# A change to a kernel

A Trainium2 kernel in raw Bass. Each change is traced through the code before it is run; then its result is given, and at the end why.

## The inputs

From the reference program:

~~~python
D_MODEL = 1024
BATCH = 1
SEQ = 256
DEPTH = 2
MEM_LEN = 256
EPS = 1e-6
SB_HEADS = 8
SB_HEAD_DIM = 64
SB_WIDTH = SB_HEADS * SB_HEAD_DIM
SB_BLOCK = 128
GLA_HEADS = 4
GLA_DK = 64
GLA_DV = 128
GLA_KW = GLA_HEADS * GLA_DK
GLA_VW = GLA_HEADS * GLA_DV
GLA_GATE_RANK = 16
GLA_GATE_TAU = 16.0
GLA_CHUNK = 64
CA_HEADS = 4
CA_HEAD_DIM = 128
CA_WIDTH = CA_HEADS * CA_HEAD_DIM
N_BRANCH = 3
IN_SPLITS = (SB_WIDTH, SB_WIDTH, SB_WIDTH, GLA_KW, GLA_KW, GLA_VW, GLA_GATE_RANK, GLA_VW, CA_WIDTH, N_BRANCH * D_MODEL)
IN_WIDTH = 3 * SB_WIDTH + 2 * GLA_KW + 2 * GLA_VW + GLA_GATE_RANK + CA_WIDTH + N_BRANCH * D_MODEL
D_FF = 2816
N_EXPERTS = 8
TOP_K = 2
D_FF_EXPERT = 3584
N_DENSE = (DEPTH + 1) // 2
N_MOE = DEPTH // 2
kernel_name = 'hybrid_sb_gla_memxattn_moe_trunk'
_drawn_inputs = setup_inputs
def setup_inputs(seed: int = 0) -> dict:
    key = jax.random.key(seed)
    ks = jax.random.split(key, 24)
    f32 = jnp.float32
    L = DEPTH
    def nrm(k, shape, fan_in):
        return jax.random.normal(k, shape, f32) * (fan_in ** -0.5)
    def gain(k, shape):
        return 1.0 + 0.1 * jax.random.normal(k, shape, f32)
    return {
        'x': jax.random.normal(ks[0], (BATCH, SEQ, D_MODEL), f32),
        'mem': jax.random.normal(ks[1], (BATCH, MEM_LEN, D_MODEL), f32),
        'mix_norm_g': gain(ks[2], (L, D_MODEL)),
        'w_in': nrm(ks[3], (L, D_MODEL, IN_WIDTH), D_MODEL),
        'sb_q_g': gain(ks[4], (L, SB_HEAD_DIM)),
        'sb_k_g': gain(ks[5], (L, SB_HEAD_DIM)),
        'gla_a_up': nrm(ks[6], (L, GLA_GATE_RANK, GLA_KW), GLA_GATE_RANK),
        'gla_a_b': 0.1 * jax.random.normal(ks[7], (L, GLA_KW), f32),
        'gla_o_g': gain(ks[8], (L, GLA_DV)),
        'ca_q_g': gain(ks[9], (L, CA_HEAD_DIM)),
        'ca_k_g': gain(ks[10], (L, CA_HEAD_DIM)),
        'mem_norm_g': gain(ks[11], (L, D_MODEL)),
        'w_mem_kv': nrm(ks[12], (L, D_MODEL, 2 * CA_WIDTH), D_MODEL),
        'w_br_sb': nrm(ks[13], (L, SB_WIDTH, D_MODEL), SB_WIDTH),
        'w_br_gla': nrm(ks[14], (L, GLA_VW, D_MODEL), GLA_VW),
        'w_br_ca': nrm(ks[15], (L, CA_WIDTH, D_MODEL), CA_WIDTH),
        'w_out': nrm(ks[16], (L, D_MODEL, D_MODEL), D_MODEL),
        'ffn_norm_g': gain(ks[17], (L, D_MODEL)),
        'ff_w_gate_up': nrm(ks[18], (N_DENSE, D_MODEL, 2 * D_FF), D_MODEL),
        'ff_w_down': nrm(ks[19], (N_DENSE, D_FF, D_MODEL), D_FF),
        'moe_w_router': nrm(ks[20], (N_MOE, D_MODEL, N_EXPERTS), D_MODEL),
        'moe_w_gate_up': nrm(ks[21], (N_MOE, N_EXPERTS, D_MODEL, 2 * D_FF_EXPERT), D_MODEL),
        'moe_w_down': nrm(ks[22], (N_MOE, N_EXPERTS, D_FF_EXPERT, D_MODEL), D_FF_EXPERT),
    }
def setup_inputs(seed=0):
    import zlib
    import numpy as np
    out = dict(_drawn_inputs(seed))
    spreads = {}
    factors = {'ca_q_g': 2.844}
    for name, (base, spread) in spreads.items():
        noise = np.random.default_rng([zlib.crc32(name.encode()), seed]).standard_normal(out[name].shape)
        drawn = base * np.exp(spread * noise) if base else spread * noise
        out[name] = __import__('jax').numpy.asarray(drawn.astype(out[name].dtype))
    for name, factor in factors.items():
        out[name] = (out[name] * factor).astype(out[name].dtype)
    return out
~~~

## The kernel

This version passes the check below. Parts that the changes do not touch are left out, as marked.

~~~python
from contextlib import ExitStack
import concourse.bass as bass
from concourse import mybir
F32 = mybir.dt.float32
F32R = mybir.dt.float32r
I32 = mybir.dt.int32
U32 = mybir.dt.uint32
ALU = mybir.AluOpType
ACT = mybir.ActivationFunctionType
AX = mybir.AxisListType
P = 128
SEQ, DM, MEM = 256, 1024, 256
NT = SEQ // P
KT = DM // P
LAYERS = 2
EPS = 1e-6
BW = 512
SB_HEADS, SB_DH = 8, 64
GLA_HEADS, GLA_DK, GLA_DV, GLA_CHUNK, GATE_RANK, GATE_TAU = 4, 64, 128, 64, 16, 16.0
CA_HEADS, CA_DH = 4, 128
BRANCHES = 3
D_FF, EXPERTS, D_EXP = 2816, 8, 3584
# ... lines 23 to 28 left out
RAW, SPLIT = 5, 5
AHEAD = SPLIT - 1
CA_DELAY = 6
# ... lines 32 to 38 stand in the diff
STEP = [(c, min(DM, D_EXP - c)) for c in range(0, D_EXP, DM)]
STEPS = len(STEP)
GU = [KT * w // EXP_SLAB for _, w in STEP]
DN = [w // P * DM // EXP_SLAB for _, w in STEP]
# ... lines 43 to 49 stand in the diff
SLOTS = EXPERTS + OVER
TURNS = 4
BIAS = 32
GAINS = 16 * LAYERS * 9
class Product:
    def __init__(self, name, layer, kind, lhs, slabs, width, banks, taker):
# ... lines 56 to 60 left out
        elif name == "ff_down":
# ... lines 62 to 68 left out
def product_table(w_in, w_mem_kv, w_br, w_out, ff_gu, ff_down, w_router):
# ... lines 70 to 72 left out
        p.first = sum(len(q.slabs) for q in table)
        p.end = p.first + len(slabs)
        p.before = [q for q in table if q.banks & banks][-3:]
# ... lines 76 to 80 left out
    def cols(name, layer, w, c, width, lhs, taker, pair=None):
# ... lines 82 to 116 left out
def trunk(nc, x_in, mem_in, mix_norm_g, w_in, sb_q_g, sb_k_g, gla_a_up, gla_a_b, gla_o_g, ca_q_g,
# ... lines 118 to 122 left out
    PRE = len(flat)
# ... lines 124 to 126 left out
    with ExitStack() as ctx:
        def sb(name, shape, dt=F32):
            return ctx.enter_context(nc.sbuf_tensor(name, shape, dt))
        def sem(name):
            return ctx.enter_context(nc.semaphore(name))
# ... lines 132 to 137 left out
        half = sb("half", [P, 16])
# ... lines 139 to 145 left out
        slot_i = sb("slot_i", [1, 1 + EXPERTS + OVER], I32)
        topu = sb("topu", [P, NT, EXPERTS], U32)
        token_of = sb("token_of", [P, 1], I32)
        with ExitStack() as trunk_only:
            def early(name, shape, dt=F32):
                return trunk_only.enter_context(nc.sbuf_tensor(name, shape, dt))
# ... lines 152 to 169 left out
            xt0 = early("xt0", [P, 2, KT, SEQ], F32R)
            r1 = early("r1", [P, 8192], F32R)
            a_up = early("a_up", [BIAS + 1, LAYERS, GLA_HEADS * GLA_DK])
        exp_raw_a = sb("exp_raw_a", [P, 10, EXP_SLAB])
        hs = sb("hs", [P, DM])
        exp_hi = sb("exp_hi", [P, EXP_RING, EXP_SLAB], F32R)
# ... lines 176 to 182 stand in the diff
        hts_end = sb("hts_end", [P, 2, HT_END, P], F32R)
        sel = sb("sel", [P, NT, P])
        selT = sb("selT", [P, SEQ], F32R)
        small = sb("small", [P, 1024])
        fold = sb("fold", [P, P], F32R)
        ysp = hts[:, :, :, :].rearrange("p s k c -> p s (k c)")
        xt1 = r1[:, 0:4096].rearrange("p (s k t) -> p s k t", s=2, k=KT)
# ... lines 190 to 220 left out
        E = EXPERTS
# ... lines 222 to 230 left out
        count, key, rank, cap, few = (sm(240 + 8 * i, E) for i in range(5))
# ... lines 232 to 235 left out
        pa = ctx.enter_context(nc.psum_tensor("pa", [P, 4 * BW], F32))
        ps = ctx.enter_context(nc.psum_tensor("ps", [P, 4 * BW], F32))
        raw_ready = [sem(f"raw_ready{i}") for i in range(RAW)]
        hi_ready, lo_ready, slab_used = sem("hi_ready"), sem("lo_ready"), sem("slab_used")
        taken = {"act": sem("act_took"), "dve": sem("dve_took"), "rows": sem("tile_took")}
        tile_done = sem("tile_done")
        side_ready, side_free = sem("side_ready"), sem("side_free")
        first_tile = [sem("mem_tile0_loaded"), sem("mem_tile1_loaded")]
        mem_reloaded = sem("mem_reloaded")
        x_loaded, gain_loaded, gains_loaded = (sem(n) for n in (
            "x_loaded", "gain_loaded", "gains_loaded"))
        consts = sem("consts")
        norm_sq, norm_ms, norm_rs, norm_done = (sem(f"norm_{n}") for n in ("sq", "ms", "rs", "done"))
        turn_ready, turn_hi, turn_lo = sem("turn_ready"), sem("turn_hi"), sem("turn_lo")
        head_ms, head_rs, head_scaled, head_done = (sem(f"head_{n}") for n in (
            "ms", "rs", "scaled", "done"))
        sb_sp, sb_uu, sb_um, sb_min, sb_exp, sb_wm, sb_hi = (sem(f"sb_{n}") for n in (
            "softplus", "u", "u_masked", "arg", "weight", "weight_masked", "hi"))
        gla_lg, gla_la, gla_exp, gla_dec, gla_sc, gla_zero, gla_mask, gla_state, \
            gla_o, gla_scaled, gla_hi = (sem(f"gla_{n}") for n in (
                "lg", "la", "exp", "dec", "scores", "zero", "masked", "states", "o",
                "scaled", "hi"))
        ca_max, ca_exp, ca_scaled, ca_pt, ca_ptv, ca_hi = (sem(f"ca_{n}") for n in (
            "max", "exp", "scaled", "pT_act", "pT_dve", "hi"))
        branch_lo = sem("branch_lo")
        merge_step = sem("merge_step")
        ff_h, ff_hi, ff_lo = (sem(f"ff_{n}") for n in ("h", "hi", "lo"))
        act_step, dve_step, pool_step = sem("act_step"), sem("dve_step"), sem("pool_step")
        r_const, r_assign, r_wd, r_table = (sem(f"route_{n}") for n in (
            "consts", "assigned", "weights", "table"))
        h_stored = sem("h_stored")
# ... lines 267 to 274 stand in the diff
        more_ready = [sem(f"more_ready{i}") for i in range(EXP_RAW)]
        def raw_slot(j):
            return w_raw[:, j % RAW, :]
        exp_slots = [exp_raw_a[:, n, :] for n in range(7)] + [exp_raw_b[:, 3, :]] \
            + [exp_raw_a[:, n, :] for n in (8, 9, 7)] + [exp_raw_b[:, n, :] for n in (1, 2, 0)]
        W_RAW_SLOT, GATES_SLOT, XT_SLOT, HN_SLOT = 8, 10, 11, 13
        assert len(exp_slots) == EXP_RAW
# ... lines 282 to 287 left out
        def in_order(side_work, product, alone):
            waiting = []
            def side():
                while waiting:
                    try:
                        next(waiting[0][1])
# ... lines 294 to 296 left out
            def finish(name=None):
                while waiting and (name is None or any(n == name for n, _ in waiting)):
                    side()
            alone["start"]()
            for p in table:
# ... lines 302 to 313 left out
                elif p is last_down:
                    waiting.append(("memory", alone["memory"](p.layer + 1)))
# ... lines 316 to 373 left out
        def _(sp):
            for t in range(NT):
                sp.dma_start(hn[:, t, :], memory_in[:, t, :]).then_inc(first_tile[t], 16)
            for s, src in enumerate(flat):
                if s == 2:
                    sp.dma_start(xs[:, :, :], tokens).then_inc(x_loaded, 16)
                if s >= RAW:
                    sp.wait_ge(lo_ready, s - RAW + 1)
                dst = raw_slot(s)[:, 0:sizes[s]]
# ... lines 383 to 395 stand in the diff
                        sp.wait_ge(norm_done, NT * (3 * LAYERS))
                    if j == XT_SLOT:
                        sp.wait_ge(slab_used, PRE)
                    if j == HN_SLOT:
                        sp.wait_ge(gathered, 1)
                        sp.wait_ge(h_stored, 16)
                    dst = exp_slots[j % EXP_RAW].rearrange("p (k n) -> p k n", k=n)
                    sp.dma_start(dst, src).then_inc(more_ready[j % EXP_RAW], 16)
                    j += 1
                def cols(c, w):
                    n = EXP_SLAB // w
                    for k in range(0, KT, n):
                        load(gate_up[bass.ds(e, 1), :, k:k + n, c:c + w]
                             .rearrange("e p k n -> p (e k) n"), n)
                def rows(s):
                    c, w = STEP[s]
                    n = EXP_SLAB // DM
                    for k in range(c // P, (c + w) // P, n):
                        load(down[bass.ds(e, 1), :, k:k + n, :].rearrange("e p k n -> p (e k) n"),
                             n)
                for s, (c, w) in enumerate(STEP):
                    cols(c, w)
                    cols(D_EXP + c, w)
                    if s > 0:
# ... lines 420 to 431 stand in the diff
            sp.wait_ge(stored, NT * 16)
        @block.gpsimd
        def _(pool):
# ... lines 435 to 623 left out
            slots = pool.value_load(slot_i[0:1, 0:1], min_val=EXPERTS, max_val=SLOTS)
# ... lines 625 to 627 left out
        def _(act):
# ... lines 629 to 634 left out
            def split(s):
                act.wait_ge(raw_ready[s % RAW], 16 * (s // RAW + 1))
                if s >= SPLIT:
                    act.wait_ge(slab_used, s - SPLIT + 1)
                n = sizes[s]
                act.activation(w_hi[:, s % SPLIT, 0:n], raw_slot(s)[:, 0:n], ACT.Copy)\
                    .then_inc(hi_ready, 1)
# ... lines 642 to 657 left out
            def turned(dst, banks, t):
# ... lines 659 to 661 left out
                act.activation(dst[:, 0, :, t * P:(t + 1) * P],
                               banks[:, t * DM:(t + 1) * DM].rearrange("p (k t) -> p k t", k=KT),
                               ACT.Copy).then_inc(turn_hi, 1)
# ... lines 665 to 691 left out
            def ffn_norm(l):
                last = l == LAYERS - 1
# ... lines 694 to 708 left out
            def bank(p, t):
# ... lines 710 to 713 left out
            def product(p, side, finish):
# ... lines 715 to 720 left out
                act.wait_ge(slab_used, p.end)
# ... lines 722 to 760 left out
            def sb_work(l):
                for c in range(SB_HEADS // 2):
# ... lines 763 to 778 left out
                    act.activation(ot[0][:, 0, c, :], ps[:, 0:SEQ], ACT.Copy).then_inc(sb_hi, 1)
                    yield
            def gla_work(l):
# ... lines 782 to 809 left out
                for par in range(2):
                    src = ps[:, par * BW:(par + 1) * BW].rearrange("p (b t d) -> p t b d", b=2, t=NT)
# ... lines 812 to 819 left out
                for t in range(NT):
                    act.activation(ot[1][:, 0, :, t * P:(t + 1) * P],
                                   ps[:, t * BW:(t + 1) * BW].rearrange("p (h t) -> p h t", h=4),
                                   ACT.Copy, scale=head_gains[:, l, 2:3]).then_inc(gla_hi, 1)
                yield
            def ca_work(l):
# ... lines 826 to 840 left out
                act.activation(pT[:, 0, :, :].rearrange("p h t -> p (h t)"), ps[:, 0:2 * BW],
                               ACT.Copy).then_inc(ca_pt, 1)
# ... lines 843 to 845 left out
                act.activation(ot[0][:, 0, :, :].rearrange("p h t -> p (h t)"), ps[:, 0:2 * BW],
                               ACT.Copy).then_inc(ca_hi, 1)
                yield
            blocks = 0
            def ff_work(width, k0):
# ... lines 851 to 854 left out
                for t in range(NT):
                    act.activation(ht[:, 0, k0:k0 + n, t * P:(t + 1) * P],
                                   ps[:, t * BW:t * BW + width].rearrange("p (k t) -> p k t", k=n),
                                   ACT.Copy).then_inc(ff_hi, 1)
                yield
            def side_work(p):
                l = p.layer
                for name in side_names(p):
                    yield name, (head_work() if name == "head" else sb_work(l) if name == "sb"
                                 else gla_work(l) if name == "gla" else ca_work(l) if name == "ca"
                                 else ff_work(p.width, hidden_tile(p)))
            in_order(side_work, product, {"start": start, "memory": memory, "x_norm": x_norm,
                                          "x_turn": x_turn, "ffn_tokens": ffn_norm})
# ... lines 868 to 892 stand in the diff
                at = i * EXP_SLABS
                used = 0
                def uses(n):
# ... lines 896 to 902 stand in the diff
                    act.wait_ge(low_folded, folds + (2 * s + up))
                    act.activation(low_part[:, 0:w], pa[:, up * DM:up * DM + w], ACT.Copy)\
                        .then_inc(low_ready, 1)
                def silu(s):
                    w = STEP[s][1]
                    if few:
                        act.wait_ge(low_folded, folds + (2 * s + 1))
                    else:
                        act.wait_ge(slab_used, at + (PRE + used))
                    act.activation(hs[:, 0:w], pa[:, 0:w], ACT.Silu).then_inc(e_silu, 1)
                def hidden_hi(s):
                    act.wait_ge(e_turned, i * STEPS + (s + 1))
                    dst, src = (hts, ps[:, DM:2 * DM]) if s < STEPS - 1 else \
                        (hts_end, pa[:, BW:2 * BW])
                    w = FEW if few else P
                    act.activation(dst[:, 0, :, 0:w],
                                   src.rearrange("p (k c) -> p k c", c=P)[:, :, 0:w], ACT.Copy)\
                        .then_inc(e_hi, 1)
                def choice_hi():
# ... lines 922 to 928 stand in the diff
                    half = GU[s] // 2
                    uses(GU[s])
                    if few:
                        low(s, 0)
                        if s > 1:
                            hidden_hi(s - 1)
                        uses(half)
                        if s == 1:
                            hidden_hi(s - 1)
                        silu(s)
                        uses(half)
                        low(s, 1)
                    else:
                        if s > 0:
                            hidden_hi(s - 1)
                        silu(s)
                        uses(GU[s])
                    if s == 0:
                        choice_hi()
                    elif s < STEPS - 1:
                        uses(DN[s - 1])
# ... lines 950 to 960 stand in the diff
            act.wait_ge(r_table, 1)
            slots = act.value_load(slot_i[0:1, 0:1], min_val=EXPERTS, max_val=SLOTS)
            with act.Fori(1, 7, 2) as i:
                expert(i, False, True)
                expert(i + 1, True, False, i * STEPS)
            with act.Fori(7, slots) as i:
                expert(i, False, False)
            act.wait_ge(slab_used, slots * EXP_SLABS + PRE)
            for c in range(0, DM, BW):
                act.activation(ysp[:, 0, c:c + BW], ps[:, c:c + BW], ACT.Copy).then_inc(y_hi, 1)
        @block.vector
        def _(dve):
# ... lines 973 to 979 left out
            def splits_until(n):
                nonlocal done
                while done < min(n, PRE):
                    s, w = done, sizes[done]
                    dve.wait_ge(hi_ready, s + 1)
                    dve.tensor_tensor(w_lo[:, s % SPLIT, 0:w], raw_slot(s)[:, 0:w],
                                      w_hi[:, s % SPLIT, 0:w].bitcast(F32), ALU.subtract)\
                        .then_inc(lo_ready, 1)
# ... lines 988 to 1051 left out
            def ffn_norm(l):
                last = l == LAYERS - 1
# ... lines 1054 to 1069 left out
            def take(p, t):
# ... lines 1071 to 1074 left out
                else:
                    dve.wait_ge(slab_used, p.end)
# ... lines 1077 to 1094 left out
            def product(p, side, finish):
# ... lines 1096 to 1102 left out
                dve.wait_ge(slab_used, p.end)
# ... lines 1104 to 1116 left out
                elif p.name == "router":
                    at = min(p.banks) * BW
                    dve.tensor_copy(logitT, pa[0:E, at:at + SEQ]).then_inc(taken["dve"], 1)
# ... lines 1120 to 1185 left out
            def gla_work(l):
                visit()
                dve.wait_ge(gla_lg, l + 1)
                dve.scalar_tensor_tensor(out=la.rearrange("p a b -> p (a b)"), in0=ps[:, 0:BW],
                                         scalar=0.0, in1=lg.rearrange("p a b -> p (a b)"),
                                         op0=ALU.min, op1=ALU.subtract).then_inc(gla_la, 1)
# ... lines 1192 to 1201 left out
                for t in range(NT):
                    v = ps[:, t * BW:(t + 1) * BW].rearrange("p (a b t) -> p a b t", a=2, b=2)
                    cols = slice(t * P, (t + 1) * P)
# ... lines 1205 to 1212 left out
                for c in range(3):
# ... lines 1214 to 1218 left out
                    last = (c + 1) * GLA_CHUNK - 1
# ... lines 1220 to 1244 left out
                for t in range(NT):
                    cols = slice(t * P, (t + 1) * P)
# ... lines 1247 to 1290 left out
            def ff_work(width, k0):
# ... lines 1292 to 1295 left out
                for t in range(NT):
                    cols = slice(t * P, (t + 1) * P)
# ... lines 1298 to 1322 left out
            link(dve.tensor_tensor(pick2, every, topi[:, :, 1:2].broadcast_to([P, NT, E]),
                                   ALU.is_equal))
# ... lines 1325 to 1339 stand in the diff
                                          .rearrange("p (t e) -> p t e", t=NT), scalar=1.0,
                                          in1=assign, op0=ALU.add, op1=ALU.mult))
            for t in range(NT):
# ... lines 1343 to 1356 stand in the diff
                dve.sem_inc(low_folded, STEPS)
                dve.sem_inc(low_ready, STEPS)
                link(dve.memset(ozero, 0.0))
# ... lines 1360 to 1365 stand in the diff
                pairs = [P, E, E]
# ... lines 1367 to 1372 stand in the diff
                link(dve.tensor_scalar(cap, few, float(FEW - CAP), float(CAP), ALU.mult, ALU.add))
                link(dve.tensor_tensor(over, count, cap, ALU.is_gt))
                link(dve.tensor_tensor_scan(oidx, over, ozero, 0.0, ALU.add, ALU.add))
# ... lines 1376 to 1381 stand in the diff
                                       order.unsqueeze(2).broadcast_to(three), ALU.is_equal))
                link(dve.tensor_tensor(spare, spare, over.unsqueeze(1).broadcast_to(three), ALU.mult))
                link(dve.tensor_tensor(mtmp, mk, iota_e.unsqueeze(1).broadcast_to(every_slot),
# ... lines 1385 to 1390 stand in the diff
                link(dve.tensor_tensor(w2, w1, wd, ALU.mult))
                link(dve.tensor_tensor(pick1, pick1, w1.unsqueeze(2).broadcast_to([P, NT, E]),
                                       ALU.mult))
# ... lines 1394 to 1399 stand in the diff
                for t in range(NT):
                    link(dve.tensor_tensor(mtmp, mk, pos[:, t:t + 1, :].broadcast_to(every_slot),
                                           ALU.mult))
                    link(dve.tensor_reduce(slot_pos[:, t, 0:SLOTS], mtmp, AX.X, ALU.add))
                    link(dve.tensor_tensor(slot_pos[:, t, E:SLOTS], slot_pos[:, t, E:SLOTS], base,
                                           ALU.subtract))
# ... lines 1406 to 1411 stand in the diff
                                  ALU.subtract).then_inc(y_lo, 1)
            def add_slot(i):
                for t in range(NT):
                    dve.wait_ge(scattered, i * NT + (t + 1))
                    q = (1 - t) * DM
                    dve.scalar_tensor_tensor(out=xs[:, t, :], in0=ps[:, q:q + DM],
                                             scalar=slot_comb[:, t, bass.ds(i, 1)],
                                             in1=xs[:, t, :], op0=ALU.mult, op1=ALU.add)\
                        .then_inc(added, 1)
            def expert(i, few, next_few, folds=0):
                nonlocal j
                at = i * EXP_SLABS
                used = 0
                def uses(n):
# ... lines 1426 to 1432 stand in the diff
                        dve.wait_ge(low_folded, folds + (2 * s + 2))
                    else:
                        dve.wait_ge(slab_used, at + (PRE + used))
                    dve.wait_ge(e_silu, i * STEPS + (s + 1))
                    dve.tensor_tensor(hs[:, 0:w], pa[:, DM:DM + w], hs[:, 0:w], ALU.mult)\
                        .then_inc(e_h, 1)
                def hidden_lo(s):
                    dve.wait_ge(e_hi, i * STEPS + (s + 1))
                    dst, src = (hts, ps[:, DM:2 * DM]) if s < STEPS - 1 else \
                        (hts_end, pa[:, BW:2 * BW])
                    w = FEW if few else P
                    lo = dst[:, 0, :, FEW:P] if few else dst[:, 1, :, :]
                    dve.tensor_tensor(lo, src.rearrange("p (k c) -> p k c", c=P)[:, :, 0:w],
                                      dst[:, 0, :, 0:w].bitcast(F32), ALU.subtract)\
                        .then_inc(e_lo, 1)
                def choose_next():
                    dve.wait_ge(selt_turned, i + 1)
                    for t in range(NT):
                        dve.tensor_scalar(sel[:, t, :], (iota_few if next_few else iota_c)[:, :],
                                          slot_pos[:, t, bass.ds(i + 1, 1)], None,
                                          ALU.is_equal).then_inc(sel_ready, 1)
                def name_tokens():
# ... lines 1455 to 1461 stand in the diff
                    if few and s == 1:
                        uses(half)
                        hidden(0)
                        choose_next()
                        uses(half)
                        uses(half)
                        hidden_lo(0)
                        uses(half)
                        uses(DN[0])
                        name_tokens()
                        hidden(1)
                        continue
# ... lines 1474 to 1487 stand in the diff
                    if 0 < s < STEPS - 1:
                        uses(DN[s - 1])
                        if few:
# ... lines 1491 to 1504 stand in the diff
            dve.wait_ge(r_table, 1)
            slots = dve.value_load(slot_i[0:1, 0:1], min_val=EXPERTS, max_val=SLOTS)
            with dve.Fori(1, 7, 2) as i:
                expert(i, False, True)
                expert(i + 1, True, False, i * STEPS)
            with dve.Fori(7, slots) as i:
                expert(i, False, False)
            for c in range(2):
                cols = slice(c * BW, (c + 1) * BW)
                dve.wait_ge(y_hi, slots + c)
                dve.tensor_tensor(ysp[:, 1, cols], ps[:, cols], ysp[:, 0, cols].bitcast(F32),
                                  ALU.subtract).then_inc(y_lo, 1)
            add_slot(slots)
        @block.tensor
        def _(pe):
# ... lines 1520 to 1562 left out
            def passes(dst, hi, lo, m_hi, m_lo, first, last):
                pe.matmul(dst, hi, m_hi, start=first, stop=False)
                pe.matmul(dst, hi, m_lo, start=False, stop=False)
                return pe.matmul(dst, lo, m_hi, start=False, stop=last)
            def product(p, side, finish):
# ... lines 1568 to 1587 left out
                def multiply(n, tiles):
                    s = p.first + n
                    pe.wait_ge(lo_ready, s + 1)
# ... lines 1591 to 1599 left out
                    for kk in range(per):
                        k = n * per + kk
                        for t in tiles:
                            hi, lo = (lhs[:, h, k, t * P:(t + 1) * P] for h in range(2))
# ... lines 1604 to 1613 left out
                for g, group in enumerate(p.groups):
                    if g not in p.by_tile:
                        if g == 0:
                            ready(range(NT))
                        multiply(group[0], range(NT)).then_inc(slab_used, 1)
                        side()
                        continue
                    for t in range(NT):
                        if g == 0:
                            ready([t])
                        for i, n in enumerate(group):
                            ins = multiply(n, [t])
                            last = n == group[-1]
                            if t == NT - 1:
                                ins.then_inc(slab_used, 1)
# ... lines 1629 to 1655 left out
            def mm(dst, a, b, start, stop):
                return pe.matmul(dst, a, b, start=start, stop=stop, skip_group_check=True)
# ... lines 1658 to 1692 left out
            def gla_work(l):
# ... lines 1694 to 1722 left out
                for b in range(2):
                    for t in range(NT):
                        for h in range(2):
                            r = slice(h * GLA_DK, (h + 1) * GLA_DK)
                            cols = slice(t * P, (t + 1) * P)
# ... lines 1728 to 1838 left out
            mm(ps[:, 2 * E:3 * E], ones[:, :], assign[:, 1, :], False, True).then_inc(side_ready, 1)
# ... lines 1840 to 1844 left out
            def scatter(n, halves=1):
                pe.wait_ge(selt_ready, n)
                pe.wait_ge(y_lo, n + (halves - 1))
                for t in range(NT):
                    for c in range(2):
                        for h in range(2):
                            dst = (1 - t) * DM + c * BW
                            ins = mm(ps[:, dst:dst + BW], selT[:, t * P:(t + 1) * P],
                                     ysp[:, h, c * BW:(c + 1) * BW], h == 0, h == 1)
                    ins.then_inc(scattered, 1)
            pe.wait_ge(sel_ready, NT)
            for k in range(KT):
                for t in range(NT):
# ... lines 1858 to 1883 stand in the diff
                    pe.wait_ge(low_ready, folds + (2 * s + up + 1))
                    for c in range(0, STEP[s][1], BW):
                        ins = mm(pa[:, up * DM + c:up * DM + c + BW], fold[:, :],
                                 low_part[:, c:c + BW], False, True)
                    ins.then_inc(low_folded, 1)
                def turn_hidden(s):
                    pe.wait_ge(e_h, i * STEPS + (s + 1))
                    dst = ps[:, DM:2 * DM] if s < STEPS - 1 else pa[:, BW:2 * BW]
# ... lines 1892 to 1895 left out
                def turn_choice():
# ... lines 1897 to 1901 left out
                    ins.then_inc(selt_turned, 1)
                def turn_tokens_of_next():
                    pe.wait_ge(token_loaded, i * 16 + 16)
                    for k in range(KT):
                        ins = pe.transpose(ps[:, DM + k * P:DM + (k + 1) * P],
                                           xg_tok[:, k * P:(k + 1) * P], ident[:, :])
                    ins.then_inc(gathered, 1)
                def down(s, part):
                    nonlocal j
                    src = hts if s < STEPS - 1 else hts_end
                    pe.wait_ge(e_lo, i * STEPS + (s + 1))
                    n = EXP_SLAB // DM
                    for q in part:
                        pe.wait_ge(lo_ready, at + (PRE + j + 1))
# ... lines 1916 to 1928 stand in the diff
                    if s > 0:
                        pe.wait_ge(e_silu, i * STEPS + s)
                    block(0, s, first)
                    if few and s == 1:
                        fold_low(0, 1)
                    block(0, s, second)
                    if s == 0 and type(i) is not int:
                        scatter(i)
                    if s == 1:
                        pe.wait_ge(selt_ready, i + 1)
                    elif s == 2:
# ... lines 1940 to 1961 left out
                half = DN[STEPS - 2] // 2
                if few:
# ... lines 1964 to 1967 left out
                    down(STEPS - 2, range(half - 1, half))
                else:
                    down(STEPS - 2, range(half))
                    turn_tokens_of_next()
                turn_hidden(STEPS - 1)
                down(STEPS - 2, range(half, 2 * half))
                down(STEPS - 1, range(DN[STEPS - 1]))
            pe.sem_inc(scattered, NT)
            expert(0, False)
            pe.wait_ge(r_table, 1)
# ... lines 1978 to 1984 stand in the diff
_INS = ["x", "mem", "mix_norm_g", "w_in", "sb_q_g", "sb_k_g", "gla_a_up", "gla_a_b", "gla_o_g",
        "ca_q_g", "ca_k_g", "mem_norm_g", "w_mem_kv", "w_br_sb", "w_br_gla", "w_br_ca", "w_out",
        "ffn_norm_g", "ff_w_gate_up", "ff_w_down", "moe_w_router", "moe_w_gate_up", "moe_w_down"]
def kernel(**inputs):
# ... lines 1989 to 1993 left out
    for name in _INS:
        a = np.ascontiguousarray(inputs[name])
        arrays[f"in_{name}"] = a
        args.append(nc.dram_tensor(f"in_{name}", a.shape, mybir.dt.from_np(a.dtype),
# ... lines 1998 to 2001 left out
~~~

## The check

Each version is built for the chip and then run in the instruction-level simulator with its race detector on. The run must end, and the outputs must be finite and agree with the reference within bounds. A version can fail by a data race, a semaphore race, a deadlock, NaN or inf, wrong values, a read of memory that it has not written, or a refusal by the build. The simulator fills memory that was never written with NaN and refuses most reads of bytes that still belong to an earlier tile.

## Change 1, to the kernel above

~~~diff
--- before.py
+++ after.py
@@ -32,7 +32,6 @@
 GROUP = 4
 EXP_SLAB = 2048
 EXP_RAW, EXP_RING = 14, 3
-EXP_AHEAD = EXP_RING
 FF_BLOCKS = [(c, min(BW, D_FF - c)) for c in range(0, D_FF, BW)]
 FF_PARTS = [FF_BLOCKS[:3], FF_BLOCKS[3:]]
 FF_KT = 3 * BW // P
@@ -43,7 +42,23 @@
 EXP_SLABS = sum(2 * a + b for a, b in zip(GU, DN))
 HT = DM // P
 HT_END = STEP[-1][1] // P
-assert EXP_SLABS % EXP_RAW == 0 and EXP_SLABS % EXP_RING == 0
+assert EXP_SLABS % EXP_RAW == 0
+UNSPLIT = (1, 5, 9, 13, 21, 25)
+assert max(UNSPLIT) < EXP_SLABS - EXP_RAW
+def ring_plan(few):
+    plan, holders = [], [n - EXP_RING for n in range(EXP_RING)]
+    for j in range(EXP_SLABS):
+        if few and j in UNSPLIT:
+            plan.append(None)
+            continue
+        place = sum(x is not None for x in plan) % EXP_RING
+        plan.append((place, holders[place]))
+        holders[place] = j
+    assert holders == [EXP_SLABS - EXP_RING + n for n in range(EXP_RING)]
+    return plan
+RINGS = {few: ring_plan(few) for few in (False, True)}
+def counted(few, j):
+    return 2 if j + 1 < EXP_SLABS and RINGS[few][j + 1] is None else 1
 CAP, FEW = P, P // 2
 FEW_SLOTS = 3
 OVER = 3
@@ -176,7 +191,11 @@
         exp_lo = sb("exp_lo", [P, EXP_RING, EXP_SLAB], F32R)
         low_part = sb("low_part", [P, DM], F32R)
         exp_raw_b = sb("exp_raw_b", [P, 4, EXP_SLAB])
-        xg = sb("xg", [P, 2, KT, P], F32R)
+        xg_a = sb("xg_a", [P, KT, P], F32R)
+        with nc.sbuf_tensor("xg_full", [P, KT, P], F32) as xg_full:
+            pass
+        xg_b = sb("xg_b", [P, KT, P], F32R)
+        xg = (xg_a, xg_b)
         hts = sb("hts", [P, 2, HT, P], F32R)
         with nc.sbuf_tensor("xg_tok", [P, DM], F32) as xg_tok:
             pass
@@ -267,8 +286,8 @@
         low_ready, low_folded = sem("low_ready"), sem("low_folded")
         sel_ready, token_found, token_ready, token_seen, token_loaded = (sem(n) for n in (
             "sel_ready", "token_found", "token_ready", "token_seen", "token_loaded"))
-        gathered, xg_hi, xg_lo, selt_turned, selt_ready = (sem(n) for n in (
-            "gathered", "xg_hi", "xg_lo", "selt_turned", "selt_ready"))
+        gathered, xg_hi, xg_lo, xg_whole, selt_turned, selt_ready = (sem(n) for n in (
+            "gathered", "xg_hi", "xg_lo", "xg_whole", "selt_turned", "selt_ready"))
         e_silu, e_h, e_turned, e_hi, e_lo, y_hi, y_lo, scattered, added = (sem(n) for n in (
             "e_silu", "e_h", "e_turned", "e_hi", "e_lo", "y_hi", "y_lo", "scattered", "added"))
         stored = sem("stored")
@@ -383,13 +402,14 @@
                 if len(src.shape) == 3:
                     dst = dst.rearrange("p (k n) -> p k n", k=src.shape[1])
                 sp.dma_start(dst, src).then_inc(raw_ready[s % RAW], 16)
-            def expert_slabs(e, i):
+            def expert_slabs(e, i, few):
                 gate_up = moe_gate_up[0].rearrange("e (k p) n -> e p k n", p=P)
                 down = moe_down[0].rearrange("e (k p) n -> e p k n", p=P)
                 j = 0
                 def load(src, n):
                     nonlocal j
-                    sp.wait_ge(lo_ready, i * EXP_SLABS + (PRE + j - EXP_RAW + 1))
+                    free = slab_used if few and j - EXP_RAW in UNSPLIT else lo_ready
+                    sp.wait_ge(free, i * EXP_SLABS + (PRE + j - EXP_RAW + 1))
                     if j == W_RAW_SLOT:
                         sp.wait_ge(lo_ready, PRE)
                     if j == GATES_SLOT:
@@ -420,12 +440,16 @@
                         rows(s - 1)
                 rows(STEPS - 1)
             sp.wait_ge(merge_step, NT * BRANCHES * LAYERS)
-            expert_slabs(0, 0)
+            expert_slabs(0, 0, False)
             sp.wait_ge(r_table, 1)
             slots = sp.value_load(slot_i[0:1, 0:1], min_val=EXPERTS, max_val=SLOTS)
-            with sp.Fori(1, slots) as i:
-                e = sp.value_load(slot_i[0:1, bass.ds(i + 1, 1)], min_val=0, max_val=EXPERTS - 1)
-                expert_slabs(e, i)
+            def expert_of(i):
+                return sp.value_load(slot_i[0:1, bass.ds(i + 1, 1)], min_val=0, max_val=EXPERTS - 1)
+            with sp.Fori(1, 7, 2) as i:
+                expert_slabs(expert_of(i), i, False)
+                expert_slabs(expert_of(i + 1), i + 1, True)
+            with sp.Fori(7, slots) as i:
+                expert_slabs(expert_of(i), i, False)
             for t in range(NT):
                 sp.wait_ge(added, slots * NT + (t + 1))
                 sp.dma_start(result[:, t, :], xs[:, t, :]).then_inc(stored, 16)
@@ -868,25 +892,30 @@
             act.preload_act_table_set("exp_and_others")
             act.wait_ge(slab_used, PRE)
             j = 0
-            def expert_split(i, n):
+            def expert_split(i, few, used):
                 nonlocal j
-                while j < min(n, EXP_SLABS):
-                    act.wait_ge(more_ready[j % EXP_RAW], i * (16 * EXP_SLABS // EXP_RAW)
-                                + 16 * (j // EXP_RAW + 1))
-                    act.wait_ge(slab_used, i * EXP_SLABS + (PRE + j - EXP_RING + 1))
-                    act.activation(exp_hi[:, j % EXP_RING, :], exp_slots[j % EXP_RAW], ACT.Copy)\
-                        .then_inc(hi_ready, 1)
+                while j < EXP_SLABS:
+                    if RINGS[few][j] is not None:
+                        place, holder = RINGS[few][j]
+                        if holder >= used:
+                            return
+                        act.wait_ge(more_ready[j % EXP_RAW], i * (16 * EXP_SLABS // EXP_RAW)
+                                    + 16 * (j // EXP_RAW + 1))
+                        act.wait_ge(slab_used, i * EXP_SLABS + (PRE + holder + 1))
+                        act.activation(exp_hi[:, place, :], exp_slots[j % EXP_RAW], ACT.Copy)\
+                            .then_inc(hi_ready, counted(few, j))
                     j += 1
-            expert_split(0, EXP_AHEAD)
+            expert_split(0, False, 0)
             act.wait_ge(r_assign, 1)
             act.activation(wd, wd, ACT.Exp).then_inc(r_wd, 1)
             act.preload_act_table_set("silu_and_others")
             def tokens_hi(n, few):
                 act.wait_ge(gathered, n)
                 w = FEW if few else P
-                act.activation(xg[:, 0, :, 0:w],
-                               ps[:, DM:2 * DM].rearrange("p (k c) -> p k c", k=KT)[:, :, 0:w],
-                               ACT.Copy).then_inc(xg_hi, 1)
+                src = ps[:, DM:2 * DM].rearrange("p (k c) -> p k c", k=KT)[:, :, 0:w]
+                act.activation(xg_a[:, :, 0:w], src, ACT.Copy).then_inc(xg_hi, 1)
+                if few:
+                    act.activation(xg_full[:, :, 0:w], src, ACT.Copy).then_inc(xg_whole, 2)
             tokens_hi(1, False)
             def expert(i, few, next_few, folds=0):
                 nonlocal j
@@ -896,7 +925,7 @@
                     nonlocal used
                     for _ in range(n):
                         used += 1
-                        expert_split(i, used + EXP_AHEAD)
+                        expert_split(i, few, used)
                 def low(s, up):
                     w = STEP[s][1]
                     act.wait_ge(slab_used, at + (PRE + used))
@@ -922,7 +951,7 @@
                     act.wait_ge(selt_turned, i + 1)
                     act.activation(selT[:, :], ps[:, DM:DM + SEQ], ACT.Copy).then_inc(selt_ready, 1)
                 if type(i) is not int:
-                    expert_split(i, EXP_AHEAD)
+                    expert_split(i, few, 0)
                     act.wait_ge(slab_used, at + PRE)
                     act.activation(ysp[:, 0, :], ps[:, 0:DM], ACT.Copy).then_inc(y_hi, 1)
                 for s in range(STEPS):
@@ -950,11 +979,14 @@
                 half = DN[STEPS - 2] // 2
                 if few:
                     tokens_hi(i + 2, next_few)
-                uses(half)
-                if not few:
+                    uses(half - 1)
+                    hidden_hi(STEPS - 1)
+                    uses(half + 1)
+                else:
+                    uses(half)
                     tokens_hi(i + 2, next_few)
-                hidden_hi(STEPS - 1)
-                uses(half)
+                    hidden_hi(STEPS - 1)
+                    uses(half)
                 uses(DN[STEPS - 1])
                 j = 0
             expert(0, False, False)
@@ -1325,15 +1357,19 @@
             link(dve.tensor_tensor(wd.unsqueeze(2), top[:, :, 1:2], top[:, :, 0:1], ALU.subtract))
             dve.tensor_tensor(assign, pick1, pick2, ALU.add).then_inc(r_assign, 1)
             j = 0
-            def expert_split(i, n):
+            def expert_split(i, few, used, at_most=EXP_SLABS):
                 nonlocal j
-                while j < min(n, EXP_SLABS):
-                    dve.wait_ge(hi_ready, i * EXP_SLABS + (PRE + j + 1))
-                    dve.tensor_tensor(exp_lo[:, j % EXP_RING, :], exp_slots[j % EXP_RAW],
-                                      exp_hi[:, j % EXP_RING, :].bitcast(F32), ALU.subtract)\
-                        .then_inc(lo_ready, 1)
+                while j < at_most:
+                    if RINGS[few][j] is not None:
+                        place, holder = RINGS[few][j]
+                        if holder >= used:
+                            return
+                        dve.wait_ge(hi_ready, i * EXP_SLABS + (PRE + j + 1))
+                        dve.tensor_tensor(exp_lo[:, place, :], exp_slots[j % EXP_RAW],
+                                          exp_hi[:, place, :].bitcast(F32), ALU.subtract)\
+                            .then_inc(lo_ready, counted(few, j))
                     j += 1
-            expert_split(0, 1)
+            expert_split(0, False, 0, 1)
             link(dve.memset(slot_pos, 0.0))
             visit()
             link(dve.scalar_tensor_tensor(out=pos, in0=ps[:, 0:NT * E]
@@ -1343,14 +1379,14 @@
                 dve.tensor_scalar(sel[:, t, :], iota_c[:, :], pos[:, t, 0:1], None,
                                   ALU.is_equal).then_inc(sel_ready, 1)
             link(dve.tensor_copy(count, ps[:, NT * E:(NT + 1) * E]))
-            expert_split(0, EXP_AHEAD)
+            expert_split(0, False, 0)
             def tokens_lo(n, few):
                 dve.wait_ge(xg_hi, n)
                 w = FEW if few else P
-                dst = xg[:, 0, :, FEW:P] if few else xg[:, 1, :, :]
+                dst = xg_a[:, :, FEW:P] if few else xg_b[:, :, :]
                 dve.tensor_tensor(dst,
                                   ps[:, DM:2 * DM].rearrange("p (k c) -> p k c", k=KT)[:, :, 0:w],
-                                  xg[:, 0, :, 0:w].bitcast(F32), ALU.subtract).then_inc(xg_lo, 1)
+                                  xg_a[:, :, 0:w].bitcast(F32), ALU.subtract).then_inc(xg_lo, 1)
             tokens_lo(1, False)
             def slot_tables():
                 dve.sem_inc(added, NT)
@@ -1360,6 +1396,7 @@
                 link(dve.memset(slot_comb, 0.0))
                 link(dve.memset(fold[:, :].bitcast(F32), 0.0))
                 link(dve.tensor_copy(fold[:, 0:FEW], ident[:, FEW:P]))
+                yield
                 link(dve.scalar_tensor_tensor(out=key, in0=count, scalar=float(E), in1=iota_e,
                                               op0=ALU.mult, op1=ALU.add))
                 link(dve.memset(key[:, 0:1], -1.0))
@@ -1367,6 +1404,7 @@
                 link(dve.tensor_tensor(ahead_of, key.unsqueeze(2).broadcast_to(pairs),
                                        key.unsqueeze(1).broadcast_to(pairs), ALU.is_gt))
                 link(dve.tensor_reduce(rank, ahead_of, AX.X, ALU.add))
+                yield
                 link(dve.tensor_scalar(few, rank, 1.0, None, ALU.is_ge))
                 link(dve.scalar_tensor_tensor(out=few, in0=rank, scalar=float(FEW_SLOTS), in1=few,
                                               op0=ALU.is_le, op1=ALU.mult))
@@ -1376,6 +1414,7 @@
                 link(dve.tensor_scalar(slotf[:, 0:1], oidx[:, E - 1:E], float(E), None, ALU.add))
                 link(dve.tensor_tensor(mk[:, 0:E, :], rank.unsqueeze(1).broadcast_to(pairs),
                                        rank_of_slot.unsqueeze(2).broadcast_to(pairs), ALU.is_equal))
+                yield
                 three, every_slot = [P, OVER, E], [P, SLOTS, E]
                 spare = mk[:, E:SLOTS, :]
                 link(dve.tensor_tensor(spare, oidx.unsqueeze(1).broadcast_to(three),
@@ -1385,6 +1424,7 @@
                                        ALU.mult))
                 link(dve.tensor_reduce(slotf[:, 1:1 + SLOTS], mtmp, AX.X, ALU.add))
                 dve.tensor_copy(slot_i[0:1, :], slotf[0:1, :]).then_inc(r_table, 1)
+                yield
                 dve.wait_ge(r_wd, 1)
                 link(dve.tensor_scalar(w1, wd, 1.0, None, ALU.add))
                 link(dve.reciprocal(w1, w1))
@@ -1394,6 +1434,7 @@
                 link(dve.tensor_tensor(pick2, pick2, w2.unsqueeze(2).broadcast_to([P, NT, E]),
                                        ALU.mult))
                 link(dve.tensor_tensor(comb, pick1, pick2, ALU.add))
+                yield
                 link(dve.tensor_tensor(mtmp[:, 0:OVER, :], spare,
                                        cap.unsqueeze(1).broadcast_to(three), ALU.mult))
                 link(dve.tensor_reduce(base, mtmp[:, 0:OVER, :], AX.X, ALU.add))
@@ -1406,6 +1447,8 @@
                     link(dve.tensor_tensor(mtmp, mk, comb[:, t:t + 1, :].broadcast_to(every_slot),
                                            ALU.mult))
                     link(dve.tensor_reduce(slot_comb[:, t, 1:1 + SLOTS], mtmp, AX.X, ALU.add))
+                    yield
+            tables = slot_tables()
             def output_lo(n):
                 dve.wait_ge(y_hi, n)
                 dve.tensor_tensor(ysp[:, 1, :], ps[:, 0:DM], ysp[:, 0, :].bitcast(F32),
@@ -1426,7 +1469,9 @@
                     nonlocal used
                     for _ in range(n):
                         used += 1
-                        expert_split(i, used + EXP_AHEAD)
+                        expert_split(i, few, used)
+                        if type(i) is int:
+                            next(tables, None)
                 def hidden(s):
                     w = STEP[s][1]
                     if few:
@@ -1455,7 +1500,7 @@
                     dve.wait_ge(token_found, i + 1)
                     dve.tensor_copy(token_of[:, :], ps[:, DM:DM + 1]).then_inc(token_ready, 1)
                 if type(i) is not int:
-                    expert_split(i, EXP_AHEAD)
+                    expert_split(i, few, 0)
                     output_lo(i)
                 for s in range(STEPS):
                     half = GU[s] // 2
@@ -1474,14 +1519,15 @@
                     uses(GU[s])
                     if s > 0:
                         hidden_lo(s - 1)
-                    elif type(i) is int:
-                        slot_tables()
-                    else:
+                    elif type(i) is not int:
                         add_slot(i)
                     uses(GU[s])
                     if not few:
                         hidden(s)
                         if s == 0:
+                            if type(i) is int:
+                                for _ in tables:
+                                    pass
                             choose_next()
                         elif s == 1:
                             name_tokens()
@@ -1491,14 +1537,16 @@
                             hidden(s)
                 half = DN[STEPS - 2] // 2
                 if few:
+                    hidden(STEPS - 1)
+                    uses(half - 1)
+                    hidden_lo(STEPS - 1)
                     tokens_lo(i + 2, next_few)
-                uses(half)
-                if few:
-                    hidden(STEPS - 1)
+                    uses(half + 1)
                 else:
+                    uses(half)
                     tokens_lo(i + 2, next_few)
-                hidden_lo(STEPS - 1)
-                uses(half)
+                    hidden_lo(STEPS - 1)
+                    uses(half)
                 uses(DN[STEPS - 1])
                 j = 0
             expert(0, False, False)
@@ -1858,26 +1906,38 @@
                     ins = mm(ps[:, DM + k * P:DM + (k + 1) * P], hn[:, t, k * P:(k + 1) * P],
                              sel[:, t, :], k % 4 == 0 and t == 0, t == NT - 1)
             ins.then_inc(gathered, 1)
-            def expert(i, few, folds=0):
+            def expert(i, few, folds=0, wholes=0):
                 at = i * EXP_SLABS
                 j = 0
-                def terms(dst, src, k, cols, first, last):
-                    m_hi, m_lo = exp_hi[:, j % EXP_RING, cols], exp_lo[:, j % EXP_RING, cols]
+                def terms(dst, hi, lo, cols, first, last):
+                    place = RINGS[few][j][0]
+                    m_hi, m_lo = exp_hi[:, place, cols], exp_lo[:, place, cols]
                     if not few:
-                        return passes(dst, src[:, 0, k, :], src[:, 1, k, :], m_hi, m_lo, first, last)
-                    pe.matmul(dst, src[:, 0, k, :], m_hi, start=first, stop=False)
-                    return pe.matmul(dst, src[:, 0, k, :], m_lo, start=False, stop=last)
+                        return passes(dst, hi, lo, m_hi, m_lo, first, last)
+                    pe.matmul(dst, hi, m_hi, start=first, stop=False)
+                    return pe.matmul(dst, hi, m_lo, start=False, stop=last)
                 def block(bank, s, part):
                     nonlocal j
                     w = STEP[s][1]
                     n = EXP_SLAB // w
                     for q in part:
-                        pe.wait_ge(lo_ready, at + (PRE + j + 1))
+                        split = RINGS[few][j] is not None
+                        if split:
+                            pe.wait_ge(lo_ready, at + (PRE + j + 1))
+                        else:
+                            pe.wait_ge(more_ready[j % EXP_RAW], i * (16 * EXP_SLABS // EXP_RAW)
+                                       + 16 * (j // EXP_RAW + 1))
                         for kk in range(n):
                             k = q * n + kk
                             for c in range(0, w, BW):
-                                ins = terms(pa[:, bank * DM + c:bank * DM + c + BW], xg, k,
-                                            slice(kk * w + c, kk * w + c + BW), k == 0, k == KT - 1)
+                                cols = slice(kk * w + c, kk * w + c + BW)
+                                dst = slice(bank * DM + c, bank * DM + c + BW)
+                                if split:
+                                    ins = terms(pa[:, dst], xg_a[:, k, :], xg_b[:, k, :], cols,
+                                                k == 0, k == KT - 1)
+                                else:
+                                    ins = mm(pa[0:FEW, dst], xg_full[:, k, 0:FEW],
+                                             exp_slots[j % EXP_RAW][:, cols], False, False)
                         ins.then_inc(slab_used, 1)
                         j += 1
                 def fold_low(s, up):
@@ -1916,13 +1976,15 @@
                         for kk in range(n):
                             k = q * n + kk
                             for c in range(0, DM, BW):
-                                ins = terms(ps[:, c:c + BW], src, k,
+                                ins = terms(ps[:, c:c + BW], src[:, 0, k, :], src[:, 1, k, :],
                                             slice(kk * DM + c, kk * DM + c + BW),
                                             s == 0 and k == 0, s == STEPS - 1 and k == HT_END - 1)
                         ins.then_inc(slab_used, 1)
                         j += 1
                 pe.wait_ge(xg_hi, i + 1)
                 pe.wait_ge(xg_lo, i + 1)
+                if few:
+                    pe.wait_ge(xg_whole, wholes)
                 for s in range(STEPS):
                     n = GU[s]
                     first, second = range(n // 2), range(n // 2, n)
@@ -1978,7 +2040,7 @@
             slots = pe.value_load(slot_i[0:1, 0:1], min_val=EXPERTS, max_val=SLOTS)
             with pe.Fori(1, 7, 2) as i:
                 expert(i, False)
-                expert(i + 1, True, i * STEPS)
+                expert(i + 1, True, i * STEPS, i + 1)
             with pe.Fori(7, slots) as i:
                 expert(i, False)
             scatter(slots, 2)
~~~

### Trace

1. Hunks in order.
- `UNSPLIT`, `ring_plan`, `RINGS`, `counted`: six slabs of a `few` expert skip the hi/lo ring; the preceding slab increments by 2.
- `xg` becomes `xg_a`, `xg_b`, plus `xg_full` (F32), opened and closed at once, so it shares bytes with `xg_b`.
- New semaphore `xg_whole`.
- SP: `load` waits on `slab_used` for unsplit slabs; loops become `Fori(1, 7, 2)` and `Fori(7, slots)`.
- ACT: `expert_split` follows `RINGS`; `tokens_hi` adds a copy of `ps[:, DM:2*DM]` into `xg_full`; the `few` tail is reordered.
- DVE: `expert_split` follows `RINGS`; `tokens_lo` uses `xg_a` and `xg_b`; `slot_tables` becomes a generator; the `few` tail is reordered.
- PE: an fp32 matmul from `exp_slots` into `pa[0:FEW]`; waits on `more_ready` and `xg_whole`.

2. Constants. STEP widths are 1024, 1024, 1024, 512; GU = [4,4,4,2], DN = [4,4,4,2], EXP_SLABS = 42. Slab order: gate0 0-3, up0 4-7, gate1 8-11, up1 12-15, down0 16-19, gate2 20-23, up2 24-27, down1 28-31, gate3 32-33, up3 34-35, down2 36-39, down3 40-41. Each unsplit slab (1, 5, 9, 13, 21, 25) is q=1 of a gate/up block: k = 2, 3, neither first nor last. 25 < 28 holds. With 36 split slabs the final holders are 39, 40, 41; both asserts pass.

3. Counts. `counted` gives 2 at j = 0, 4, 8, 12, 20, 24, so `hi_ready` and `lo_ready` still gain 42 per expert. After slab 0 the value is at+PRE+2, after slab 2 it is +3. Waits for j+1 on split j: j=0 asks +1 and is met by the jump to +2; j=2 asks +3. Could another increment meet +1? Each semaphore has one in-order producer, so only that jump does. SP uses `slab_used` for the value j+1 of an unsplit slab, and PE increments it once per slab, unsplit included. `xg_whole` gains 2 per `few` expert; PE waits `wholes` = 2, 4, 6 for i = 1, 3, 5, which match.

4. Raw slot reuse. PE reads `exp_slots[1]` after `more_ready[1]`; SP reloads it at j=15 after `slab_used` ≥ at+PRE+2, the completion of slab 1's last matmul. Slab 25 is reloaded at j=39, inside the same expert. At j < 14 the index j-14 is negative, outside UNSPLIT, and slabs 28-41 of the previous expert are all split. The slot is guarded on both sides.

5. Progress of the ring. In the `few` plan slab 0 takes place 0 (holder -3), slab 2 place 1 (holder -2), slab 3 place 2 (holder -1), slab 4 place 0 (holder 0). Holder always lies below j, and a split is issued when `used` = holder+1, which is PE progress reachable without slab j. For non-`few`, holder = j-3 gives j < used+3, the old rule. No cycle forms.

6. Accumulation. k=0 has `start=True` on 128 partitions and clears the bank; k=0, 1 set the bits for all quadrants. The unsplit matmul adds full x times full W onto partitions 0-63 with `start=False`. Rows 64-127 hold the low terms of the other k, and `fold_low` adds them down. Both operands are F32, shapes [128,64] and [128,512], output at partition 0. The sum is correct.

7. The alias `xg_full` / `xg_b`. Is `xg_b` written before each non-`few` read? `tokens_lo(i+2, False)` writes all of it. In DVE's `few` tail it follows `hidden(STEPS-1)`, which waits on `low_folded`, long after slab 25, the last read of `xg_full`. ACT writes `xg_full` in a non-`few` tail after `uses(half)` with used 38, having waited on `slab_used` past slab 35, the last `xg_b` read. In a `few` expert `terms` ignores `lo`, and `xg_full[:, k, 0:FEW]` is exactly what was written. The alias is ordered and space does not grow.

8. The added ACT copy and its neighbours. Both copies read `ps[:, DM:2*DM]`, banks 2 and 3 of `ps`, all 128 partitions. The first carries `then_inc(xg_hi, 1)`. DVE's `tokens_lo` has only `dve.wait_ge(xg_hi, n)` before it reads `ps[:, DM:2 * DM]`. The second copy, `act.activation(xg_full[:, :, 0:w], src, ACT.Copy).then_inc(xg_whole, 2)`, is issued after that increment. Does DVE wait for it? First trip: non-`few` expert 1, `tokens_hi(3, True)`. DVE runs `uses(half)` to used 38, which splits slab 40 after `hi_ready` from ACT's split of slab 40, issued before `tokens_hi`. Then `tokens_lo(3, True)` waits `xg_hi` ≥ 3 only. No DVE line waits on `xg_whole`; only PE does, at the start of the next expert. So on `xg_hi` = 3, ACT begins the second read of banks 2-3 while DVE begins its read of the same banks and quadrants. The Trainium skill, "PSUM — Partial Sum Buffer", states that ScalarE and VectorE accessing one bank and quadrant together collide, read against read included, with wrong data for the readers. In the passing version ACT read these banks once and DVE followed on `xg_hi`. The new pair has no ordering edge; it recurs at experts 3 and 5.

9. Later PE writes to those banks. `scatter(i+1)` of the next expert follows `pe.wait_ge(xg_whole, wholes)`, so the second copy is covered against PE. `turn_hidden(STEPS-1)` writes `pa[:, BW:2*BW]`, a different tensor.

10. Reordered `few` tail. ACT: `tokens_hi`, used 37, `hidden_hi(3)`, then the rest. DVE: `hidden(3)`, used 37, `hidden_lo(3)`, `tokens_lo`. PE turns the hidden after down slabs 36-37, which need `lo_ready` for 36 and 37 (holders 33, 34, split by used 35). `e_h` for step 3 is issued earlier than before. `e_turned` needs nothing behind `hidden_hi`. Part of PE's `few` branch is left out; the printed lines give no cycle. `tokens_lo` overwrites `xg_b` only, after `xg_hi`.

11. Generator `slot_tables`. Expert 0, s=0, runs eight `uses` steps and seven yields, then drains before `choose_next`, which reads `slot_pos`. The `r_wd` wait is met early by ACT. `r_table` is raised before any engine's `value_load`. Interleaved splits write only `exp_lo`, disjoint from the table buffers, and the `link` chain keeps its order.

12. Weighing. Counts, ring, raw slots, alias and arithmetic close. The one open fault is step 8: the copy into `xg_full` and `tokens_lo` read `ps` banks 2-3 from two engines, both released by the same event, on every schedule, first in expert 1's tail. The forecast is a data race in the form of a PSUM bank conflict. A pass remains possible only if two unordered PSUM reads go unreported.

Verdict before the run: it fails with a data race (chance of passing: 22 in 100).

### Result

The version failed with a data race.

~~~text
PsumBankConflict: PSUM bank conflict (core 0): DVE READ(ps) and the earlier Activation READ(ps) both use PSUM bank 6, partitions 0-31, and nothing orders them: the earlier instruction is Activation instruction #553 and engine DVE is only synchronized with Activation instructions through #552.
Prior Instruction I-3474 : ACT Activation out=[dt.float32@xg_full_set:[[1024, 128], [128, 8], [1, 64]]] in=[dt.float32@ps_set+1024:[[2048, 128], [128, 8], [1, 64]], 0, 1, 0] func=ActivationFunctionType.Copy  update:S[xg_whole]+=2
Current Instruction I-5638 : DVE TensorTensor wait:S[xg_hi]>=R[DVE_tmp_5635] out=[dt.float32r@xg_a_set+64:[[1024, 128], [128, 8], [1, 64]]] in=[dt.float32@ps_set+1024:[[2048, 128], [128, 8], [1, 64]], dt.float32@xg_a_set:[[1024, 128], [128, 8], [1, 64]]] op=AluOpType.subtract  update:S[xg_lo]++1
~~~

## Trying a fix

Step 8 found this fault. Activation #553 is the `xg_full` copy (I-3474); the `xg_hi` wait orders DVE's subtract (I-5638) only through #552, the `xg_a` copy. Bank 6 is the first of the two banks at `ps+1024`. The `xg_hi` increment must follow both reads.

~~~diff
--- before.py
+++ after.py
@@ -914,7 +914,7 @@
                 w = FEW if few else P
                 src = ps[:, DM:2 * DM].rearrange("p (k c) -> p k c", k=KT)[:, :, 0:w]
-                act.activation(xg_a[:, :, 0:w], src, ACT.Copy).then_inc(xg_hi, 1)
                 if few:
                     act.activation(xg_full[:, :, 0:w], src, ACT.Copy).then_inc(xg_whole, 2)
+                act.activation(xg_a[:, :, 0:w], src, ACT.Copy).then_inc(xg_hi, 1)
             tokens_hi(1, False)
             def expert(i, few, next_few, folds=0):
~~~

With the `xg_full` copy first, `xg_hi` comes from the later ACT instruction, so DVE's wait covers both reads. All counts, including `xg_whole` at 2, 4, 6, and all space stay the same. Both copies still follow `gathered`, and the last `xg_b` read precedes them. No wait stands between the two copies, so there is no new cycle. The remaining risk is a second fault, in the reordered `few` tail or the unsplit matmuls, that the first error hid. Chance of passing: 82 in 100.

The patched version passed the check.

The pass confirms that the swap closes the reported conflict and that no second fault shows in the reordered `few` tail or the unsplit matmuls; the patched version was not run on a chip. It cures the fault by real order. It gives up only the overlap of DVE's subtract with ACT's second copy. A wait on `xg_whole` in `tokens_lo` for `few` would be another place to mend.

## Why change 1 failed

The rule comes from the Trainium skill, "PSUM — Partial Sum Buffer": ScalarE and VectorE must not access one bank and quadrant together, reads included. Before the change `xg_hi` sat on the only read of these banks in `tokens_hi`. That page gives ScalarE a strict FIFO queue. On a chip, overlapping reads would bring `PSUM_COLLISION`, status 1004 and wrong data (not run on a chip).

The trace in hindsight. The forecast was right, by the real cause. Step 8 decided it, and its "it recurs at experts 3 and 5" holds as well: `Fori(1, 7, 2)` gives i = 1, 3, 5, and each of these trips calls `tokens_hi(i + 2, True)`. The result settles step 12's doubt: two unordered PSUM reads are reported. Step 10 rested partly on left-out lines of PE's `few` branch; the patched version keeps that tail, and the alias of step 7, unchanged, and passes.

To carry over. When a second ScalarE read of a PSUM bank is added beside one whose increment releases a VectorE read of that bank in the same quadrant, check that the VectorE read is ordered against the added read as well, by the increment on the later ScalarE read or by a wait of its own; two reads from different engines collide too.
